# A change to a kernel

A Trainium2 kernel in raw Bass. Each change is traced through the code before it is run; then its result is given, and at the end why.

## The inputs

From the reference program:

~~~python
D_MODEL = 1024
BATCH = 1
SEQ = 256
DEPTH = 2
DEC_BATCH = 8
DEC_SEQ = 8
PAST_LEN = 256
PAGE_SIZE = 128
N_EVEN = (DEPTH + 1) // 2
N_ODD = DEPTH // 2
MOBA_HEADS = 8
MOBA_HEAD_DIM = 64
MOBA_BLOCK = 256
MOBA_TOPK = 3
QUERY_BLOCK = 128
ROPE_THETA = 10000.0
HG_HEADS = 4
HG_DK = 128
HG_DV = 128
HG_CHUNK = 64
LRU_WIDTH = D_MODEL
LRU_HEADS = 4
LRU_BLOCK = LRU_WIDTH // LRU_HEADS
CONV_WIDTH = 4
LRU_C = 8.0
N_GROUPS = 4
EXPERTS_PER_GROUP = 4
N_EXPERTS = N_GROUPS * EXPERTS_PER_GROUP
EXPERT_TOPK = 2
EXPERT_FF = D_MODEL // 2
NORM_EPS = 1e-6
MOBA_WIDTH = MOBA_HEADS * MOBA_HEAD_DIM
HG_KEY_WIDTH = HG_HEADS * HG_DK
HG_VAL_WIDTH = HG_HEADS * HG_DV
EVEN_SPLITS = (MOBA_WIDTH, 2 * MOBA_WIDTH, 3 * MOBA_WIDTH,
               3 * MOBA_WIDTH + HG_KEY_WIDTH,
               3 * MOBA_WIDTH + 2 * HG_KEY_WIDTH,
               3 * MOBA_WIDTH + 2 * HG_KEY_WIDTH + HG_VAL_WIDTH)
EVEN_IN_WIDTH = 3 * MOBA_WIDTH + 2 * HG_KEY_WIDTH + 2 * HG_VAL_WIDTH
~~~

The reference program's inputs, by name, type and shape:

~~~text
x_prompt: float32 [1, 256, 1024]
x_sample: float32 [8, 8, 1024]
c_prompt: float32 [1, 1024]
c_sample: float32 [8, 1024]
cache_k: float32 [1, 20, 128, 8, 64]
cache_v: float32 [1, 20, 128, 8, 64]
state_hgrn: float32 [1, 8, 4, 128, 128]
state_conv: float32 [1, 8, 3, 1024]
state_lru: float32 [1, 8, 1024]
page_table: int32 [8, 2]
ada_w: float32 [2, 1024, 6144]
ada_b: float32 [2, 6144]
norm_mix: float32 [2, 1024]
norm_ffn: float32 [2, 1024]
norm_final: float32 [1024]
w_in_even: float32 [1, 1024, 3584]
w_out_even: float32 [1, 1024, 1024]
hg_lower_bounds: float32 [2, 512]
hg_norm_w: float32 [1, 128]
w_in_odd: float32 [1, 1024, 2048]
conv_w: float32 [1, 4, 1024]
conv_b: float32 [1, 1024]
lru_wa: float32 [1, 4, 256, 256]
lru_ba: float32 [1, 1024]
lru_wx: float32 [1, 4, 256, 256]
lru_bx: float32 [1, 1024]
lru_lambda: float32 [1, 1024]
w_out_odd: float32 [1, 1024, 1024]
router_group_w: float32 [2, 1024, 4]
router_group_b: float32 [2, 4]
router_expert_w: float32 [2, 1024, 16]
router_expert_b: float32 [2, 16]
moe_w1: float32 [2, 16, 1024, 512]
moe_w3: float32 [2, 16, 1024, 512]
moe_w2: float32 [2, 16, 512, 1024]
~~~

## The kernel

This version passes the check below. Parts that the changes do not touch are left out, as marked.

~~~python
from contextlib import ExitStack
import numpy as np
import concourse.bass as bass
from concourse import mybir
P = 128
D = 1024
DT = D // P
NP_TOK, NS_SEQ, S_LEN = 256, 8, 8
NS_TOK = NS_SEQ * S_LEN
T = NP_TOK + NS_TOK
NSEQ = 1 + NS_SEQ
TT = 3
TROWS = (128, 128, 64)
HEADS, DH = 8, 64
PAIRS = HEADS // 2
HG = 4
CH = 8
NCHUNK = T // CH
PAGE = 128
PAST_PAGES = 2
GROUPS, EPG = 4, 4
NE = GROUPS * EPG
FF = 512
FT = FF // P
CONV = 4
N_PHYS = 20
EPS = 1e-6
SCALE = DH ** -0.5
FAR = -1e30
WIN = 72
SLOTS = 128
NOWHERE = 1000.0
PIECE = 4096
RING = 4
ADA_PIECES = 12
ADA_LAGS = 2
ADA_BESIDE = (1, 1, 1, 1, 1, 1, 1, 1, 0, 0)
ADA_HEADS = ADA_PIECES - ADA_LAGS - sum(ADA_BESIDE)
AT_ADA = 0
AT_EVEN = ADA_PIECES
AT_ADA1 = AT_EVEN + 4
AT_QKV = AT_ADA1 + ADA_PIECES - ADA_HEADS
AT_ADA_LATE = AT_QKV + 3
AT_EVEN_OUT = AT_ADA_LATE + ADA_HEADS
AT_MOE = (AT_EVEN_OUT + 2, AT_EVEN_OUT + 2 + 3 * NE + 7)
AT_ODD = AT_MOE[0] + 3 * NE
AT_LRU = AT_ODD + 4
AT_ODD_OUT = AT_LRU + 1
N_PIECES = AT_MOE[1] + 3 * NE
W1, W3, W2 = (0, 2, 5, 8), (1, 4, 7, 10), (3, 6, 9, 11)
assert AT_ODD_OUT + 2 == AT_MOE[1] and N_PIECES % RING == 0 and ADA_PIECES % RING == 0
C_ADAB = 0
C_NMIX = C_ADAB + 96
C_NFFN = C_NMIX + 16
C_NFIN = C_NFFN + 16
C_LB = C_NFIN + 8
C_HGW = C_LB + 8
C_CONVW = C_HGW + 1
C_CONVB = C_CONVW + 32
C_BA = C_CONVB + 8
C_BX = C_BA + 8
C_LAM = C_BX + 8
N_COLS = C_LAM + 8
K_ID = 0
K_COS = K_ID + P
K_SIN = K_COS + TT * DH
K_MP = K_SIN + TT * DH
K_MS = K_MP + 384
K_CM = K_MS + 256
K_RANK = K_CM + 4
K_EPS = K_RANK + 4
K_TRI = K_EPS + 1
K_IOTA = K_TRI + P
K_SGN = K_IOTA + P
K_OFF = K_SGN + NE
N_CONST = K_OFF + NE
ALU = mybir.AluOpType
ACT = mybir.ActivationFunctionType
F32 = mybir.dt.float32
BF16 = mybir.dt.bfloat16
AX = mybir.AxisListType.X
class Chain:
    def __init__(self, eng, sem):
        self.eng, self.sem, self.n, self.it, self.per = eng, sem, 0, None, 0
    def enter(self, it, per):
        self.it, self.per, self.start = it, per, self.n
    def leave(self, trips):
        assert self.n - self.start == self.per, (self.n - self.start, self.per)
        self.n, self.it = self.start + self.per * trips, None
    def __call__(self, ins):
        ins.then_inc(self.sem, 1)
        self.n += 1
        self.eng.wait_ge(self.sem, self.n if self.it is None else self.it * self.per + self.n)
def build(nc, I, O):
    ctx = ExitStack()
    with ctx:
        sems = {}
        def sem(name):
            if name not in sems:
                sems[name] = ctx.enter_context(nc.semaphore(name))
            return sems[name]
        def sb(name, *shape, dt=F32):
            return ctx.enter_context(nc.sbuf_tensor(name, list(shape), dt))
# ... lines 104 to 121 left out
        SCR = 24064
        scr = sb("scr", P, SCR)
        banks = ctx.enter_context(nc.psum_tensor("banks", [P, 8, 512], F32))
        ps = [banks[:, b, :] for b in range(8)]
        sadd = sb("sadd", P, 2, NS_TOK)
        def carve(at, *shape):
            n = int(np.prod(shape))
            assert at + n <= SCR, (at, n)
            v = scr[:, at:at + n]
            if len(shape) == 1:
                return v
            names = "abcd"[:len(shape)]
            return v.rearrange(f"p ({' '.join(names)}) -> p {' '.join(names)}",
                               **{c: s for c, s in zip(names, shape)})
        ident = const[:, K_ID:K_ID + P]
        B = HG * T
# ... lines 138 to 147 left out
        S_END = carve(12 * B, NSEQ, HG, P)
        S_ST = carve(12 * B + NSEQ * 512, 8, HG, P)
# ... lines 150 to 156 left out
        QX = carve(7168, PAIRS, NS_SEQ, 64)
        KV = [carve(at, 2, 2, 512) for at in (9216, 11264, 12 * B, 12 * B + 2048)]
# ... lines 159 to 168 left out
        def mrow(j):
            return (mrow0 if j < ADA_PIECES else mrow1 if j < 2 * ADA_PIECES - ADA_HEADS else mrow2)[:, j % 2, :]
        def ada_bank(j):
            return (j % 2, 2) if j < ADA_PIECES else (4, 5) if j < 2 * ADA_PIECES - ADA_HEADS else (6, 7)
# ... lines 173 to 190 left out
        sel = carve(472, TT, NE)
        fits = carve(520, 16)
        yacc = carve(4840, DT, T)
        cdiag = carve(600, TT, P)
        cb = carve(1000, 2, T)
        sig = carve(1640, 2, T)
        act = carve(2280, 2, FT, T)
        pick0 = carve(600, TT, 4, WIN)
        pick = carve(22400, TT * 4 * WIN // 2).bitcast(BF16)\
            .rearrange("p (t e n) -> p t e n", t=TT, e=4)
        rest = carve(21312, D)
        spread = carve(1464, 2, TT, SLOTS)
        now = carve(2232, 2, TT, 4)
        back = carve(2256, T)
        sg = carve(2576, 2, FT, WIN)
        utok = carve(7400, TT, D)
        uparts = carve(15848, 3 * TT * D // 2).bitcast(BF16).rearrange("p (i t n) -> p i t n", i=3, t=TT)
        acts = carve(10472, 4, FT, SLOTS)
        xe = carve(12520, DT, 4, WIN)
        ye = carve(14824, 2, 512)
        def shift(s):
            l, w = s // 2, s % 2
            return mods[:, l, 24 * w:24 * w + 8, :]
        def gate(s):
            l, w = s // 2, s % 2
            return mods[:, l, 24 * w + 16:24 * w + 24, :]
        block = ctx.enter_context(nc.Block())
        @block.sync
        def _(sp):
            for s in range(RING):
                sp.dma_start(ring[s][:, :], I["w"][s, :, :]).then_inc(sem(f"piece_in{s}"), 16)
            with sp.Fori(1, N_PIECES // RING) as r:
                for s in range(RING):
                    sp.wait_ge(sem(f"piece_used{s}"), r)
                    sp.dma_start(ring[s][:, :], I["w"][r * RING + s, :, :]).then_inc(sem(f"piece_in{s}"), 16)
        @block.gpsimd
        def _(pool):
# ... lines 228 to 248 left out
            def zero(l):
                pool.wait_ge(sem("u_ready"), 2 * l + 2)
                pool.memset(yacc, 0.0).then_inc(sem("zeroed"), 1)
                pool.memset(acts, 0.0).then_inc(sem("zeroed"), 1)
            psteps = Chain(pool, sem("pool_step"))
            def split(l):
                for t, r in enumerate(TROWS):
                    u = rest[0:r, :]
                    if TT * l + t:
                        pool.wait_ge(sem("utok_split"), TT * l + t)
                    pool.wait_ge(sem("utok_ev"), 6 * l + 2 * t + 2)
                    psteps(pool.tensor_tensor(u, utok[0:r, t, :], uparts[0:r, 0, t, :], ALU.subtract))
                    psteps(pool.tensor_copy(uparts[0:r, 1, t, :], u))
                    psteps(pool.tensor_tensor(u, u, uparts[0:r, 1, t, :], ALU.subtract))
                    pool.tensor_copy(uparts[0:r, 2, t, :], u).then_inc(sem("utok_split"), 1)
            pool.wait_ge(sem("kv_stored"), 64)
            zero(0)
# ... lines 266 to 277 left out
        def _(e):
            def loads(*which):
                for name, dst in which:
                    e.dma_start(dst, I[name]).then_inc(sem(f"{name}_in"), 16)
# ... lines 282 to 296 left out
            def router(l):
                for n, (dst, src) in enumerate(((rt[:, :, 4:8], rt[:, :, 0:4]), (rt[:, :, 41:42], rt[:, :, 40:41]))):
                    e.wait_ge(sem("rexp_in"), 2 * l + n + 1)
                    e.activation(dst, src, ACT.Exp).then_inc(sem("rexp_out"), 1)
            def dense(l):
                def expert(n, it=None):
                    for f in range(FT):
                        k = n * FT + f
                        base = 0 if it is None else it * (4 * FT)
                        e.wait_ge(sem(f"h1_ps{l}"), base + k + 1)
                        if it is not None or k >= 2:
                            e.wait_ge(sem(f"h13_used{l}"), base + k - 1)
                        e.activation(sig[:, f % 2, :], ps[2 * (f % 2)][:, 0:T], ACT.Sigmoid)\
                            .then_inc(sem(f"sg_ready{l}"), 1)
                for n in range(4):
                    expert(n)
                with e.Fori(1, 4) as it:
                    for n in range(4):
                        expert(n, it)
            def routed(l):
                def four(it=None):
                    def k(x, per):
                        return x if it is None else it * per + x
                    for d in range(DT):
                        e.wait_ge(sem(f"xe_ps{l}"), k(d + 1, DT))
                        e.copy(xe[:, d, :, :], ps[5 + d % 2][:, 0:4 * WIN].rearrange("p (e n) -> p e n", e=4))\
                            .then_inc(sem(f"xe_ev{l}"), 1)
                    for n in range(4):
                        e.wait_ge(sem(f"h1_ps{l}"), k(n + 1, 4))
                        if it is not None or n >= 2:
                            e.wait_ge(sem(f"act_in{l}"), k(n - 1, 4))
                        e.activation(sg[:, n % 2, :, :], ps[2 + n % 2][:, 0:FT * WIN].rearrange("p (f n) -> p f n", f=FT),
                                     ACT.Sigmoid).then_inc(sem(f"sg_ready{l}"), 1)
                        if n >= 2:
# ... lines 331 to 348 left out
            def ada_row(j, trips=None):
                k = 0 if trips is None else trips * RING
                e.wait_ge(sem("ada_ps"), k + j + 1)
                if trips is not None or j >= 2:
                    e.wait_ge(sem("ada_turned"), k + j - 1)
                e.copy(mrow(j), ps[ada_bank(j)[0]][0:NSEQ, :]).then_inc(sem("ada_row"), 1)
# ... lines 355 to 401 left out
            e.activation(aT, rT, ACT.Exp).then_inc(sem("a_ready"), 1)
            e.activation(t1, rT, ACT.Tanh, scale=-1.0).then_inc(sem("a_ready"), 1)
# ... lines 404 to 412 left out
        def _(pe):
            mm = pe.matmul
            def piece(n, rounds=None):
                v = 16 * (n // RING + 1)
                pe.wait_ge(sem(f"piece_in{n % RING}"), v if rounds is None else rounds * 16 + v)
            gone = []
            def used(n):
                gone.append(n % RING)
            def group(out, pairs, first=True, final=True):
                for i, (a, b) in enumerate(pairs):
                    last = mm(out, a, b, start=(first and i == 0), stop=(final and i == len(pairs) - 1))
                    if gone and i < len(pairs) - 1:
                        last.then_inc(sem(f"piece_used{gone.pop(0)}"), 1)
                return last
            def norm(n):
                for c in range(2):
                    pe.wait_ge(sem("sq_ready"), 2 * n + c + 1)
                for t, rows in enumerate(TROWS):
                    last = group(ps[7][0:rows, t:t + 1],
                                 [(tmp[:, k, P * t:P * t + rows], ones[:, 0:1]) for k in range(DT)])
                last.then_inc(sem("sumsq_ready"), 1)
                pe.wait_ge(sem("rdiag_ready"), n + 1)
                for t, rows in enumerate(TROWS):
                    last = mm(ps[6][:, P * t:P * t + rows], ones[0:rows, :], diag[0:rows, t, 0:rows],
                              start=True, stop=True)
                last.then_inc(sem("rstd_ready"), 1)
            def project(at, src, name, n0=0, src_tiles=DT):
                piece(at)
                for m in range(4):
                    n = n0 + m
                    if n >= 4:
                        pe.wait_ge(sem(f"{name}_ev"), n - 3)
                    last = group(ps[n % 4][:, 0:T],
                                 [(w8[at % RING][:, k, P * m:P * m + P], src[:, k, :]) for k in range(DT)])
                    last.then_inc(sem(f"{name}_ps"), 1)
                used(at)
            pe.wait_ge(sem("cT_in"), 16)
            def ada_product(j, at, trips=None):
                k = 0 if trips is None else trips * RING
                bank = ps[ada_bank(j)[0]]
                piece(at, trips)
                if j >= ADA_PIECES:
                    pe.wait_ge(sem("ada_row"), j)
                elif trips is not None or j >= 2:
                    pe.wait_ge(sem("ada_row"), k + j - 1)
                group(bank[0:NSEQ, :], [(cT[:, kk, :], w8[at % RING][:, kk, :]) for kk in range(DT)])\
                    .then_inc(sem("ada_ps"), 1)
                used(at)
            def ada_turn(j, trips=None):
                k = 0 if trips is None else trips * RING
                pe.wait_ge(sem("ada_row"), k + j + 1)
                if trips is not None or j >= 1:
                    pe.wait_ge(sem("ada_ev"), k + j)
                bank = ps[ada_bank(j)[1]]
                for m in range(4):
                    last = mm(bank[:, NSEQ * m:NSEQ * m + NSEQ], mrow(j)[:, P * m:P * m + P],
                              ident[0:NSEQ, 0:NSEQ], start=True, stop=True)
                last.then_inc(sem("ada_turned"), 1)
# ... lines 471 to 488 left out
            for d in range(CH):
                if d == 1:
                    pe.wait_ge(sem("ada_row"), ADA_PIECES + 1)
                X = (xlag, xlag2)[d % 2]
# ... lines 493 to 500 left out
            def turn(t, which=(0, 1)):
                rows = TROWS[t]
                if t == 0:
                    pe.wait_ge(sem("ktil_ready"), 1)
                for n in which:
                    src = (suf, prj[:, 8:12, :])[n]
                    if 2 * t + n >= 1:
                        pe.wait_ge(sem("turn_ev"), 2 * t + n)
                    for h in range(HG):
                        last = pe.transpose(ps[7][0:rows, P * h:P * h + P], src[:, h, P * t:P * t + rows], ident)
                    last.then_inc(sem("turn_ps"), 1)
# ... lines 512 to 526 left out
            def outputs(G):
                if G < 8:
                    pe.wait_ge(sem("chain"), 2 * G + 2)
                if G >= 1:
                    pe.wait_ge(sem("inter_ev"), G)
                for c in range(4):
                    j = 4 * G + c
                    for h in range(HG):
                        S = S_ST[:, j % 8, h, :] if G < 8 else S_END[:, j - 31, h, :]
                        last = mm(ps[6][:, 32 * h + 8 * c:32 * h + 8 * c + 8], S, prj[:, h, 8 * j:8 * j + 8],
                                  start=True, stop=True)
                last.then_inc(sem("inter_ps"), 1)
# ... lines 539 to 597 left out
            def prompt_scores(h):
                p, e = h // 2, 64 * (h % 2)
                if h >= 2:
                    pe.wait_ge(sem("pmask_done"), h - 1)
                o = ps[h % 2]
                mm(o[:, 0:128], qT[e:e + 64, p, 0:128], kTn[e:e + 64, p, 0:128], start=True, stop=True)
                mm(o[:, 128:384], qT[e:e + 64, p, 128:256], kTn[e:e + 64, p, 0:256], start=True, stop=True)\
                    .then_inc(sem("pscore_ps"), 1)
# ... lines 606 to 670 left out
            def project_out(at, src, name):
                for i in range(2):
                    project(at + i, src, name, 4 * i)
            pe.wait_ge(sem("spv_ev"), 4)
            project_out(AT_EVEN_OUT, mixT, "res0")
            def router(l):
                pe.wait_ge(sem("u_ready"), 2 * l + 2)
                if l == 0:
                    pe.wait_ge(sem("rw_in"), 16)
                    pe.wait_ge(sem("rb_in"), 16)
                for t, rows in enumerate(TROWS):
                    last = group(ps[5][0:rows, 20 * t:20 * t + 20],
                                 [(uT[:, k, P * t:P * t + rows], rw[:, l, k, :]) for k in range(DT)]
                                 + [(ones[0:1, 0:rows], rb[0:1, l, :])])
                last.then_inc(sem("logits_ps"), 1)
            def dense(l):
                def expert(n, it=None):
                    at1, at3, at2 = (AT_MOE[l] + w[n] for w in (W1, W3, W2))
                    r3 = None if it is None else it * 3
                    def k(v, per):
                        return v if it is None else it * (4 * per) + v
                    pe.wait_ge(sem(f"cdiag_ready{l}"), k(n + 1, 1))
                    for t, rows in enumerate(TROWS):
                        last = mm(ps[7][:, P * t:P * t + rows], ones[0:rows, :], cdiag[0:rows, t, 0:rows],
                                  start=True, stop=True)
                    last.then_inc(sem(f"cb_ps{l}"), 1)
                    piece(at1, r3)
                    piece(at3, r3)
                    for f in range(FT):
                        g = FT * n + f
                        if it is not None or g >= 2:
                            pe.wait_ge(sem(f"h13_used{l}"), k(g - 1, FT))
                        for i, at in enumerate((at1, at3)):
                            w = w8[at % RING]
                            last = group(ps[2 * (f % 2) + i][:, 0:T],
                                         [(w[:, kk, P * f:P * f + P], uT[:, kk, :]) for kk in range(DT)])
                            if f == FT - 1:
                                used(at)
                        last.then_inc(sem(f"h1_ps{l}"), 1)
                    piece(at2, r3)
                    pe.wait_ge(sem(f"act_ready{l}"), k(FT * (n + 1), FT))
                    for m in range(DT):
                        g = DT * n + m
                        if it is not None or g >= 3:
                            pe.wait_ge(sem(f"out_ev{l}"), k(g - 2, DT))
                        last = group(ps[4 + m % 3][:, 0:T],
                                     [(w4[at2 % RING][:, f, P * m:P * m + P], act[:, n % 2, f, :]) for f in range(FT)])
                        last.then_inc(sem(f"out_ps{l}"), 1)
                    used(at2)
                for n in range(4):
                    expert(n)
                with pe.Fori(1, 4) as it:
                    for n in range(4):
                        expert(n, it)
                group(ps[7][:, 0:1], [(ones[:, :], ones[:, 0:1])] * 2)
# ... lines 726 to 741 left out
            def routed(l):
                def four(it=None):
                    def k(x, per):
                        return x if it is None else it * per + x
# ... lines 746 to 749 left out
                    if later:
                        pe.wait_ge(sem("utok_split"), TT * (l + 1))
                    else:
                        pe.wait_ge(sem("utok_ev"), 6 * l + 6)
                    for d in range(DT):
                        if later or d >= 2:
                            pe.wait_ge(sem(f"xe_ev{l}"), k(d - 1, DT))
                        last = group(ps[5 + d % 2][:, 0:4 * WIN].rearrange("p (e n) -> p e n", e=4),
                                     [(uparts[0:r, i, t, P * d:P * d + P], pick[0:r, t, :, :])
                                      for t, r in enumerate(TROWS) for i in range(3)] if later else
                                     [(utok[0:r, t, P * d:P * d + P], pick0[0:r, t, :, :]) for t, r in enumerate(TROWS)])
                        last.then_inc(sem(f"xe_ps{l}"), 1)
                    pe.wait_ge(sem(f"xe_ev{l}"), k(DT, DT))
                    def hidden(e, at, bank, name):
                        piece(at, r3)
                        if name == "h1" and (later or e >= 2):
                            pe.wait_ge(sem(f"act_in{l}"), k(e - 1, 4))
                        if name == "h3" and (later or e >= 1):
                            pe.wait_ge(sem(f"act_in{l}"), k(e, 4))
                        for f in range(FT):
                            last = group(ps[bank][:, WIN * f:WIN * f + WIN],
                                         [(w8[at % RING][:, kk, P * f:P * f + P], xe[:, kk, e, :]) for kk in range(DT)])
                        last.then_inc(sem(f"{name}_ps{l}"), 1)
                        used(at)
                    def outputs_of(e):
                        at, pair = at2[e], e // 2
                        piece(at, r3)
                        if e % 2 == 0 and (later or pair >= 1):
                            pe.wait_ge(sem(f"ye_evv{l}"), k(pair, 2))
                            pe.wait_ge(sem(f"ye_eva{l}"), k(pair, 2))
                        pe.wait_ge(sem(f"act_in{l}"), k(e + 1, 4))
                        for half in range(2):
                            last = group(ps[5 + half], [(acts[:, e, f, :], w4[at % RING][:, f, 512 * half:512 * half + 512])
                                                        for f in range(FT)], first=(e % 2 == 0), final=(e % 2 == 1))
                        if e % 2:
                            last.then_inc(sem(f"ye_ps{l}"), 1)
                        used(at)
                    def scatter(pair):
                        pe.wait_ge(sem(f"spread_ready{l}"), k(pair + 1, 2))
                        if later or pair >= 1:
                            pe.wait_ge(sem(f"out_ev{l}"), k(8 * pair - 2, 16))
                        for t, r in enumerate(TROWS):
                            last = group(ps[1][:, P * t:P * t + r], [(spread[0:r, i, t, :], ident[0:r, 0:r]) for i in range(2)])
                        last.then_inc(sem(f"back_ps{l}"), 1)
                        pe.wait_ge(sem(f"ye_evv{l}"), k(pair + 1, 2))
                        pe.wait_ge(sem(f"ye_eva{l}"), k(pair + 1, 2))
                        pe.wait_ge(sem(f"back_ev{l}"), k(pair + 1, 2))
                        for d in range(DT):
                            if d >= 3:
                                pe.wait_ge(sem(f"out_ev{l}"), k(8 * pair + d - 2, 16))
                            elif d < 2 and (later or pair >= 1):
                                pe.wait_ge(sem(f"out_ev{l}"), k(8 * pair + d - 1, 16))
                            mm(ps[(7, 0, 1)[d % 3]][:, 0:T], ye[:, d // 4, P * (d % 4):P * (d % 4) + P], back,
                               start=True, stop=True).then_inc(sem(f"out_ps{l}"), 1)
                    hidden(0, at1[0], 2, "h1")
                    hidden(0, at3[0], 4, "h3")
                    hidden(1, at1[1], 3, "h1")
                    outputs_of(0)
                    hidden(1, at3[1], 4, "h3")
                    hidden(2, at1[2], 2, "h1")
                    outputs_of(1)
                    hidden(2, at3[2], 4, "h3")
                    scatter(0)
                    hidden(3, at1[3], 3, "h1")
                    outputs_of(2)
                    hidden(3, at3[3], 4, "h3")
                    outputs_of(3)
                    scatter(1)
                four()
                with pe.Fori(1, 4) as it:
                    four(it)
            def experts(l):
                slots(l)
                pe.wait_ge(sem("over_ready"), l + 1)
                over = pe.value_load(over_i[0:1, 0:1], min_val=0, max_val=T)
                before = list(gone)
                with pe.If(over > 0):
                    dense(l)
                after = list(gone)
                gone[:] = before
                with pe.Else():
                    routed(l)
                assert gone == after
            norm(1)
            router(0)
            experts(0)
            norm(2)
            pe.wait_ge(sem("u_ready"), 3)
            for i in range(4):
                project(AT_ODD + i, uT, "odd", 4 * i)
            pe.wait_ge(sem("conv_ready"), CONV)
            piece(AT_LRU)
            wl = ring[AT_LRU % RING][:, :].rearrange("p (g h k n) -> p g h k n", g=2, h=4, k=2)
            for m in range(16):
                g, h, j = m // 8, m % 8 // 2, m % 2
                if m >= 4:
                    pe.wait_ge(sem("lru_ev"), m - 3)
                last = group(ps[4 + m % 4][:, 0:T], [(wl[:, g, h, k, P * j:P * j + P], xc[:, 2 * h + k, :]) for k in range(2)])
                last.then_inc(sem("lru_ready"), 1)
            used(AT_LRU)
            pe.wait_ge(sem("odd_mix_ready"), 1)
            project_out(AT_ODD_OUT, xc, "res1")
            norm(3)
            router(1)
            experts(1)
            norm(4)
            assert not gone
        @block.vector
        def _(v):
            step = Chain(v, sem("v_step"))
            tt, ts, stt, cp = v.tensor_tensor, v.tensor_scalar, v.scalar_tensor_tensor, v.tensor_copy
            MUL, ADD, SUB, MAX, MIN, EQ, GE = ALU.mult, ALU.add, ALU.subtract, ALU.max, ALU.min, ALU.is_equal, ALU.is_ge
            def over(ap, n, axis=2):
                s = list(ap.shape)
                return ap.unsqueeze(axis).broadcast_to(s[:axis] + [n] + s[axis:])
            def bt(x):
                return x.rearrange("p (b t) -> p b t", t=S_LEN)
            def bt3(x):
                return x.rearrange("p m (b t) -> p m b t", t=S_LEN)
            def norm_roots(n):
                v.wait_ge(sem("rms_ready"), 2 * n + 2)
                step(v.reciprocal(stat[:, 4:6], stat[:, 0:2]))
                step(v.reciprocal(stat[0:64, 6:7], stat[0:64, 2:3]))
                for t, rows in enumerate(TROWS):
                    last = ts(diag[0:rows, t, :], ident[0:rows, :], stat[0:rows, 4 + t:5 + t], None, MUL)
                last.then_inc(sem("rdiag_ready"), 1)
                v.wait_ge(sem("rstd_ready"), n + 1)
                step(tt(tmp[:, :, :], hT[:, :, :], over(ps[6][:, 0:T], DT, 1), MUL))
            def norm(n):
                if n:
                    norm_roots(n)
                if n == 4:
                    for m in range(DT):
                        last = ts(uT[:, m, :], tmp[:, m, :], cols[:, C_NFIN + m:C_NFIN + m + 1], None, MUL)
                    last.then_inc(sem("y_ready"), 1)
                    return
                for m in range(DT):
                    ts(uT[:, m, 0:NP_TOK], tmp[:, m, 0:NP_TOK], gain[:, n, m, 0:1], shift(n)[:, m, 0:1], MUL, ADD)
                step(tt(bt3(uT[:, :, NP_TOK:T]), bt3(tmp[:, :, NP_TOK:T]), over(gain[:, n, :, 1:NSEQ], S_LEN, 3), MUL))
                tt(bt3(uT[:, :, NP_TOK:T]), bt3(uT[:, :, NP_TOK:T]), over(shift(n)[:, :, 1:NSEQ], S_LEN, 3), ADD)\
                    .then_inc(sem("u_ready"), 1)
            def residual(n, name):
                for m in range(DT):
                    v.wait_ge(sem(f"{name}_ps"), m + 1)
                    src = ps[m % 4]
                    step(tt(bt(sadd[:, m % 2, :]), bt(src[:, NP_TOK:T]), over(gate(n)[:, m, 1:NSEQ], S_LEN), MUL))
                    stt(hT[:, m, 0:NP_TOK], src[:, 0:NP_TOK], gate(n)[:, m, 0:1], hT[:, m, 0:NP_TOK], MUL, ADD)\
                        .then_inc(sem(f"{name}_ev"), 1)
                    last = tt(hT[:, m, NP_TOK:T], hT[:, m, NP_TOK:T], sadd[:, m % 2, :], ADD)
                last.then_inc(sem("h_ready"), 1)
            def top1(src, m, eq, c, oh):
                step(v.tensor_reduce(rt[:, :, m:m + 1], src, AX, MAX))
                step(tt(rt[:, :, eq:eq + 4], src, rt[:, :, m:m + 1].broadcast_to([P, TT, 4]), GE))
                step(tt(rt[:, :, eq:eq + 4], rt[:, :, eq:eq + 4], over(const[:, K_RANK:K_RANK + 4], TT, 1), MUL))
                step(v.tensor_reduce(rt[:, :, c:c + 1], rt[:, :, eq:eq + 4], AX, MAX))
                step(tt(rt[:, :, oh:oh + 4], rt[:, :, eq:eq + 4], rt[:, :, c:c + 1].broadcast_to([P, TT, 4]), EQ))
            def router(l):
                if l == 0:
                    v.wait_ge(sem("kv_stored"), 64)
                step(v.memset(lg, 0.0))
                v.memset(comb[:, :, NE:NE + 4], 0.0)
                v.wait_ge(sem("logits_ps"), l + 1)
                cp(lg[:, 0:2, :], ps[5][:, 0:40].rearrange("p (t n) -> p t n", t=2))
                step(cp(lg[0:64, 2, :], ps[5][0:64, 40:60]))
                top1(lg[:, :, 0:4], 8, 12, 16, 20)
                tt(rt[:, :, 0:4], lg[:, :, 0:4], rt[:, :, 8:9].broadcast_to([P, TT, 4]), SUB).then_inc(sem("rexp_in"), 1)
                for g in range(GROUPS):
                    last = tt(rt[:, :, 24 + 4 * g:28 + 4 * g], lg[:, :, 4 + 4 * g:8 + 4 * g],
                              rt[:, :, 20 + g:21 + g].broadcast_to([P, TT, 4]), MUL)
                step(last)
                step(tt(rt[:, :, 24:32], rt[:, :, 24:32], rt[:, :, 32:40], ADD))
                step(tt(rt[:, :, 44:48], rt[:, :, 24:28], rt[:, :, 28:32], ADD))
                top1(rt[:, :, 44:48], 48, 12, 16, 52)
                step(stt(rt[:, :, 56:60], rt[:, :, 52:56], FAR, rt[:, :, 44:48], MUL, ADD))
                top1(rt[:, :, 56:60], 60, 12, 16, 64)
                tt(rt[:, :, 40:41], rt[:, :, 60:61], rt[:, :, 48:49], SUB).then_inc(sem("rexp_in"), 1)
                v.wait_ge(sem("rexp_out"), 2 * l + 2)
                step(v.tensor_reduce(rt[:, :, 9:10], rt[:, :, 4:8], AX, ADD))
                step(ts(rt[:, :, 10:11], rt[:, :, 41:42], 1.0, None, ADD))
                step(tt(rt[:, :, 10:11], rt[:, :, 10:11], rt[:, :, 9:10], MUL))
                step(v.reciprocal(rt[:, :, 68:69], rt[:, :, 10:11]))
                step(tt(rt[:, :, 69:70], rt[:, :, 68:69], rt[:, :, 41:42], MUL))
                tt(rt[:, :, 52:56], rt[:, :, 52:56], rt[:, :, 68:69].broadcast_to([P, TT, 4]), MUL)
                step(tt(rt[:, :, 64:68], rt[:, :, 64:68], rt[:, :, 69:70].broadcast_to([P, TT, 4]), MUL))
                step(tt(rt[:, :, 72:76], rt[:, :, 52:56], rt[:, :, 64:68], ADD))
                for g in range(GROUPS):
                    last = tt(comb[:, :, 4 * g:4 * g + 4], rt[:, :, 72:76],
                              rt[:, :, 20 + g:21 + g].broadcast_to([P, TT, 4]), MUL)
                step(last)
            def slots(l):
                sgn, off = const[:, K_SGN:K_SGN + NE], const[:, K_OFF:K_OFF + NE]
                slots_ = slot[:, :, 0:NE]
                step(ts(sel, comb[:, :, 0:NE], 0.0, None, ALU.is_gt))
                v.memset(slot, 0.0).then_inc(sem("sel_ready"), 1)
                v.wait_ge(sem("sel_ready"), l + 1)
                v.wait_ge(sem("pos_ps"), l + 1)
                cp(slot[:, 0:2, 0:NE], ps[6][:, 0:2 * NE].rearrange("p (t n) -> p t n", t=2))
                step(cp(slot[0:64, 2, 0:NE], ps[6][0:64, 2 * NE:3 * NE]))
                v.tensor_reduce(fits[0:1, 0:1], ps[6][0:1, 64:64 + NE], AX, MAX)
                v.tensor_reduce(fits[0:1, 4:12], ps[6][0:1, 64:64 + NE].rearrange("p (a b) -> p a b", b=2), AX, ADD)
                step(tt(slots_, slots_, over(sgn, TT, 1), MUL))
                step(v.tensor_reduce(fits[0:1, 1:2], fits[0:1, 4:12], AX, MAX))
                ts(fits[0:1, 0:1], fits[0:1, 0:1], -float(WIN), None, ADD)
                ts(fits[0:1, 1:2], fits[0:1, 1:2], -float(SLOTS), None, ADD)
                step(tt(slots_, slots_, over(off, TT, 1), ADD))
                step(ts(fits[0:1, 2:3], fits[0:1, 0:1], fits[0:1, 1:2], None, MAX))
                step(tt(slots_, slots_, sel, MUL))
                ts(over_i[0:1, 0:1], fits[0:1, 2:3], 0.0, None, MAX).then_inc(sem("over_ready"), 1)
                step(ts(slots_, slots_, -NOWHERE, None, ADD))
            def routed(l):
                link = Chain(v, sem(f"expert_step{l}"))
                iota = const[:, K_IOTA:K_IOTA + SLOTS]
                def picks(after=None):
                    at = slice(0, 4) if after is None else bass.ds(after * 4 + 4, 4)
                    cp(now[:, 0, :, :], slot[:, :, at])
                    link(cp(now[:, 1, :, :], comb[:, :, at]))
                    for e in range(4):
                        w = iota[:, 0:WIN] if e % 2 == 0 else iota[:, SLOTS - WIN:SLOTS]
                        last = tt((pick0 if after is None else pick)[:, :, e, :], over(w, TT, 1), now[:, 0, :, e:e + 1].broadcast_to([P, TT, WIN]), EQ)
                    last.then_inc(sem(f"pick_ready{l}"), 1)
                def four(it=None):
                    def k(x, per):
                        return x if it is None else it * per + x
                    later = it is not None
                    def spread_pair(pair):
                        if later or pair >= 1:
                            v.wait_ge(sem(f"back_ps{l}"), k(pair, 2))
                        for i in range(2):
                            for t, r in enumerate(TROWS):
                                e = 2 * pair + i
                                last = ts(spread[0:r, i, t, :], iota[0:r, :], now[0:r, 0, t, e:e + 1],
                                          now[0:r, 1, t, e:e + 1], EQ, MUL)
                        last.then_inc(sem(f"spread_ready{l}"), 1)
                    def gated(e):
                        lo = 0 if e % 2 == 0 else SLOTS - WIN
                        a, s = acts[:, e, :, lo:lo + WIN], sg[:, e % 2, :, :]
                        h1, h3 = (ps[b][:, 0:FT * WIN].rearrange("p (f n) -> p f n", f=FT) for b in (2 + e % 2, 4))
                        v.wait_ge(sem(f"sg_ready{l}"), k(e + 1, 4))
                        link(tt(s, s, h1, MUL))
                        v.wait_ge(sem(f"h3_ps{l}"), k(e + 1, 4))
                        tt(a, s, h3, MUL).then_inc(sem(f"act_in{l}"), 1)
                    def half_out(pair):
                        v.wait_ge(sem(f"ye_ps{l}"), k(pair + 1, 2))
                        cp(ye[:, 0, :], ps[5][:, :]).then_inc(sem(f"ye_evv{l}"), 1)
                    def gather_out(pair):
                        v.wait_ge(sem(f"back_ps{l}"), k(pair + 1, 2))
                        cp(back, ps[1][:, 0:T]).then_inc(sem(f"back_ev{l}"), 1)
                    def add_out(pair):
                        for d in range(DT):
                            v.wait_ge(sem(f"out_ps{l}"), k(8 * pair + d + 1, 16))
                            tt(yacc[:, d, :], yacc[:, d, :], ps[(7, 0, 1)[d % 3]][:, 0:T], ADD).then_inc(sem(f"out_ev{l}"), 1)
                    spread_pair(0)
                    gated(0)
                    gated(1)
                    half_out(0)
                    gated(2)
                    gather_out(0)
                    add_out(0)
                    spread_pair(1)
                    gated(3)
                    picks(0 if it is None else it)
                    half_out(1)
                    gather_out(1)
                    add_out(1)
                    v.wait_ge(sem(f"out_ev{l}"), k(16, 16))
                picks()
                four()
                with v.Fori(1, 4) as it:
                    link.enter(it - 1, 5)
                    four(it)
                    link.leave(3)
            def experts(l):
                slots(l)
                v.wait_ge(sem("zeroed"), 2 * l + 2)
                v.wait_ge(sem("over_ready"), l + 1)
                full = v.value_load(over_i[0:1, 0:1], min_val=0, max_val=T)
                with v.If(full > 0):
                    dense(l)
                with v.Else():
                    routed(l)
                n = 2 * l + 1
                for m in range(DT):
                    stt(hT[:, m, 0:NP_TOK], yacc[:, m, 0:NP_TOK], gate(n)[:, m, 0:1], hT[:, m, 0:NP_TOK], MUL, ADD)
                step(tt(bt3(yacc[:, :, NP_TOK:T]), bt3(yacc[:, :, NP_TOK:T]), over(gate(n)[:, :, 1:NSEQ], S_LEN, 3), MUL))
                tt(hT[:, :, NP_TOK:T], hT[:, :, NP_TOK:T], yacc[:, :, NP_TOK:T], ADD).then_inc(sem("h_ready"), 1)
            def dense(l):
                step = Chain(v, sem(f"expert_step{l}"))
                def expert(n, it=None):
                    def k(x, per):
                        return x if it is None else it * (4 * per) + x
                    if it is not None or n >= 1:
                        v.wait_ge(sem(f"cb_ps{l}"), k(n, 1))
                    for t, rows in enumerate(TROWS):
                        c = comb[0:rows, t, n:n + 1] if it is None else comb[0:rows, t, bass.ds(it * 4 + n, 1)]
                        last = ts(cdiag[0:rows, t, :], ident[0:rows, :], c, None, MUL)
                    last.then_inc(sem(f"cdiag_ready{l}"), 1)
                    v.wait_ge(sem(f"cb_ps{l}"), k(n + 1, 1))
                    step(cp(cb[:, n % 2, :], ps[7][:, 0:T]))
                    for f in range(FT):
                        v.wait_ge(sem(f"sg_ready{l}"), k(FT * n + f + 1, FT))
                        s, h1, h3 = sig[:, f % 2, :], ps[2 * (f % 2)][:, 0:T], ps[2 * (f % 2) + 1][:, 0:T]
                        a = act[:, n % 2, f, :]
                        step(tt(a, s, h1, MUL))
                        tt(a, a, h3, MUL).then_inc(sem(f"h13_used{l}"), 1)
                        v.wait_ge(sem(f"h13_used{l}"), k(FT * n + f + 1, FT))
                        tt(a, a, cb[:, n % 2, :], MUL).then_inc(sem(f"act_ready{l}"), 1)
                    for m in range(DT):
                        v.wait_ge(sem(f"out_ps{l}"), k(DT * n + m + 1, DT))
                        tt(yacc[:, m, :], yacc[:, m, :], ps[4 + m % 3][:, 0:T], ADD).then_inc(sem(f"out_ev{l}"), 1)
                    v.wait_ge(sem(f"out_ev{l}"), k(DT * (n + 1), DT))
                for n in range(4):
                    expert(n)
                with v.Fori(1, 4) as it:
                    step.enter(it - 1, 4 * (1 + FT))
                    for n in range(4):
                        expert(n, it)
                    step.leave(3)
            v.wait_ge(sem("cols_in"), 16)
            v.wait_ge(sem("const_in"), 16)
            tt(stat[:, 12:16], cols[:, C_LB:C_LB + 4], cols[:, C_LB + 4:C_LB + 8], SUB).then_inc(sem("lb_in"), 1)
            flat_mods = mods[:, :, :, :].rearrange("p l m b -> p (l m) b")
            def ada(j, trips=None):
                at = 4 * j if trips is None else trips * (4 * RING) + 4 * j
                v.wait_ge(sem("ada_turned"), j + 1 if trips is None else trips * RING + (j + 1))
                tt(flat_mods[:, bass.ds(at, 4), :],
                   ps[ada_bank(j)[1]][:, 0:4 * NSEQ].rearrange("p (m b) -> p m b", b=NSEQ),
                   over(cols[:, bass.ds(at + C_ADAB, 4)], NSEQ), ADD).then_inc(sem("ada_ev"), 1)
            def gains(l):
                v.wait_ge(sem("ada_ev"), ADA_PIECES * (l + 1))
                for w in range(2):
                    c = (C_NMIX, C_NFFN)[w] + 8 * l
                    last = stt(gain[:, 2 * l + w, :, :], mods[:, l, 24 * w + 8:24 * w + 16, :], 1.0,
                               over(cols[:, c:c + 8], NSEQ), ADD, MUL)
                step(last)
            for j in range(RING):
                if j == RING - 2:
                    norm_roots(0)
                ada(j)
            with v.Fori(1, ADA_PIECES // RING) as it:
                for j in range(RING):
                    ada(j, it)
            gains(0)
            norm(0)
            for n in range(16):
                v.wait_ge(sem("prj_ps"), n + 1)
                cp(prj[:, n, :], ps[n % 4][:, 0:T]).then_inc(sem("prj_ev"), 1)
            v.wait_ge(sem("lb_ready"), 1)
            v.wait_ge(sem("hsig_ready"), 3)
            v.wait_ge(sem("prj_ev"), 16)
            step(ts(stat[:, 28:32], stat[:, 8:12], -1.0, 1.0, MUL, ADD))
            tt(prj[:, 0:4, :], prj[:, 0:4, :], xlag, MUL)
            tt(prj[:, 12:16, :], prj[:, 12:16, :], wlag[0], MUL)
            for h in range(HG):
                last = ts(prj[:, 4 + h, :], tlag[:, h, :], stat[:, 28 + h:29 + h], stat[:, 8 + h:9 + h], MUL, ADD)
            step(last)
            q_, f_, v_ = prj[:, 0:4, :], prj[:, 4:8, :], prj[:, 8:12, :]
            def c8(x):
                return x.rearrange("p h (c t) -> p (h c) t", t=CH)
            def lag_out(d):
                v.wait_ge(sem("lag_ps"), d + 1)
                s = banks[:, 4 * (d % 2):4 * (d % 2) + 4, 0:NCHUNK * (CH - d)].rearrange("p h (c t) -> p h c t", t=CH - d)
                vals = v_.rearrange("p h (c t) -> p h c t", t=CH)[:, :, :, 0:CH - d]
                dst = (oB if d == 0 else tlag).rearrange("p h (c t) -> p h c t", t=CH)[:, :, :, d:CH]
                last = tt(dst, s, vals, MUL)
                last.then_inc(sem("lag_ev"), 1)
                v.wait_ge(sem("lag_ev"), d + 1)
                if d:
                    step(tt(c8(oB)[:, :, d:CH], c8(oB)[:, :, d:CH], c8(tlag)[:, :, d:CH], ADD))
            step(ts(kf, f_, -1.0, 1.0, MUL, ADD))
            for d in range(CH):
                X, W, W0 = (xlag, xlag2)[d % 2], wlag[d % 2], (wlag[(d + 1) % 2] if d > 1 else kf)
                if d >= 2:
                    v.wait_ge(sem("lag_ps"), d - 1)
                if d == 0:
                    tt(X, q_, kf, MUL).then_inc(sem("xlag_ready"), 1)
                else:
                    step(tt(c8(W)[:, :, d:CH], c8(f_)[:, :, d:CH], c8(W0)[:, :, d - 1:CH - 1], MUL))
                    tt(c8(X)[:, :, d:CH], c8(q_)[:, :, d:CH], c8(W)[:, :, d:CH], MUL).then_inc(sem("xlag_ready"), 1)
                if d >= 1:
                    lag_out(d - 1)
            lag_out(CH - 1)
            cp(c8(pre)[:, :, 0:1], c8(f_)[:, :, 0:1])
            step(v.memset(c8(suf)[:, :, CH - 1:CH], 1.0))
            for i in range(1, CH):
                j = CH - 1 - i
                tt(c8(pre)[:, :, i:i + 1], c8(pre)[:, :, i - 1:i], c8(f_)[:, :, i:i + 1], MUL)
                step(tt(c8(suf)[:, :, j:j + 1], c8(suf)[:, :, j + 1:j + 2], c8(f_)[:, :, j + 1:j + 2], MUL))
            tt(suf, suf, kf, MUL)
            tt(q_, q_, pre, MUL)
            for h in range(HG):
                last = v.memset(S_ST[:, 0, h, :], 0.0)
            last.then_inc(sem("ktil_ready"), 1)
            v.wait_ge(sem("ktil_ready"), 1)
            v.wait_ge(sem("s0_in"), 16)
            def turn(t):
                rows = TROWS[t]
                v.wait_ge(sem("turn_ps"), 2 * t + 1)
                cp(ktok[0:rows, t % 2, :], ps[7][0:rows, :]).then_inc(sem("turn_ev"), 1)
                v.wait_ge(sem("turn_ps"), 2 * t + 2)
                for c in range(4):
                    last = ts(vexp[0:rows, t % 2, c, :], ps[7][0:rows, :], const[0:rows, K_CM + c:K_CM + c + 1], None, MUL)
                last.then_inc(sem("turn_ev"), 1)
            def chain(G):
                for half in range(2):
                    u = 2 * G + half
                    v.wait_ge(sem("upd_ps"), u + 1)
                    for c in (2 * half, 2 * half + 1):
                        j = 4 * G + c
                        if G < 8:
                            if c == 3 and G >= 1:
                                v.wait_ge(sem("inter_ps"), G)
                            elif G >= 2:
                                v.wait_ge(sem("inter_ps"), G - 1)
                        elif c == 0:
                            v.wait_ge(sem("inter_ps"), G + 1)
                        for h in range(HG):
                            S = S_ST[:, j % 8, h, :] if G < 8 else S_END[:, j - 31, h, :]
                            So = (S_END[:, 0, h, :] if j == 31 else S_ST[:, (j + 1) % 8, h, :]) if G < 8 else S
                            U = ps[2 * (u % 2) + h // 2][:, 256 * (h % 2) + P * (c % 2):256 * (h % 2) + P * (c % 2) + P]
                            last = stt(So, S, pre[:, h, 8 * j + 7:8 * j + 8], U, MUL, ADD)
                        if c % 2 == 0:
                            step(last)
                    last.then_inc(sem("chain"), 1)
                    v.wait_ge(sem("chain"), u + 1)
            def inter(G):
                v.wait_ge(sem("inter_ps"), G + 1)
                tt(oB[:, :, 32 * G:32 * G + 32], oB[:, :, 32 * G:32 * G + 32],
                   ps[6][:, 0:128].rearrange("p (h n) -> p h n", h=HG), ADD).then_inc(sem("inter_ev"), 1)
            turn(0)
            ada(ADA_PIECES)
            beside = ADA_PIECES + ADA_LAGS
            for G in range(NCHUNK // 4):
                if G < 8:
                    chain(G)
                if G % 4 == 1 and G // 4 + 1 < TT:
                    turn(G // 4 + 1)
                for _ in range(ADA_BESIDE[G]):
                    ada(beside - 1)
                    beside += 1
                inter(G)
                if G >= 8:
                    chain(G)
            ada(beside - 1)
            v.wait_ge(sem("orms_ready"), 2)
            step(v.reciprocal(stat[:, 32:40], stat[:, 16:24]))
            step(v.reciprocal(stat[0:64, 40:44], stat[0:64, 24:28]))
            for t, rows in enumerate(TROWS):
                for h in range(HG):
                    c = 32 + 4 * t + h
                    last = ts(odiag[0:rows, t, h, :], ident[0:rows, :], stat[0:rows, c:c + 1], None, MUL)
            last.then_inc(sem("odiag_ready"), 1)
            v.wait_ge(sem("orstd_ready"), 1)
            step(stt(tlag, oB, cols[:, C_HGW:C_HGW + 1], banks[:, 0:4, 0:T], MUL, MUL))
            tt(mixT[:, 4:8, :], tlag, prj[:, 12:16, :], MUL).then_inc(sem("hgrn_done"), 1)
            v.wait_ge(sem("hgrn_done"), 1)
            v.memset(QX, 0.0)
            for n in range(9):
                t, rows = n % 3, TROWS[n % 3]
                v.wait_ge(sem("qkv_ps"), n + 1)
                src = ps[n % 6][0:rows, :]
                if n >= 6:
                    cp(vtok[0:rows, t, :], src).then_inc(sem("qkv_ev"), 1)
                    continue
                x = src.rearrange("p (h d) -> p h d", d=DH)
                a = rt1[0:rows, :].rearrange("p (h d) -> p h d", d=DH)
                b = rt2[0:rows, :].rearrange("p (h d) -> p h d", d=DH)
                cos = const[0:rows, K_COS + DH * t:K_COS + DH * t + DH]
                sin = const[0:rows, K_SIN + DH * t:K_SIN + DH * t + DH]
                tt(a, x, over(cos, HEADS, 1), MUL)
                tt(b[:, :, 0:32], x[:, :, 32:64], over(sin[:, 0:32], HEADS, 1), MUL)
                step(tt(b[:, :, 32:64], x[:, :, 0:32], over(sin[:, 32:64], HEADS, 1), MUL))
                dst = (qtok, ktk)[n // 3][0:rows, t, :]
                tt(dst, rt1[0:rows, :], rt2[0:rows, :], ADD).then_inc(sem("qkv_ev"), 1)
                v.wait_ge(sem("qkv_ev"), n + 1)
            for n in range(9, 15):
                w, t = (n - 9) // 3, n % 3
                rows = TROWS[t]
                v.wait_ge(sem("qkv_ps"), n + 1)
                cp(qkT[:, w, :, P * t:P * t + rows], ps[n % 6][:, :].rearrange("p (a n) -> p a n", a=4)[:, :, 0:rows])\
                    .then_inc(sem("qkv_ev"), 1)
            v.wait_ge(sem("qkv_ev"), 15)
            for p in range(PAIRS):
                for e in range(2):
                    last = cp(QX[64 * e:64 * e + 64, p, :, 16 * p + 8 * e:16 * p + 8 * e + 8],
                              bt(qkT[64 * e:64 * e + 64, 0, p, NP_TOK:T]))
            last.then_inc(sem("qx_ready"), 1)
            def prompt_front(h):
                s = sm[:, h % 2, :]
                v.wait_ge(sem("pscore_ps"), h + 1)
                x = sc[:, h % 2, :]
                stt(x, ps[h % 2][:, 0:384], SCALE, const[:, K_MP:K_MP + 384], MUL, ADD).then_inc(sem("pmask_done"), 1)
                v.wait_ge(sem("pmask_done"), h + 1)
                v.tensor_reduce(s[:, 2:3], x[:, 0:128], AX, MAX)
                step(v.tensor_reduce(s[:, 3:4], x[:, 128:384], AX, MAX))
                ts(s[:, 0:2], s[:, 2:4], -1.0, None, MUL).then_inc(sem("pmax_ready"), 1)
            def prompt_scale(h):
                s, x = sm[:, h % 2, :], sc[:, h % 2, :]
                v.wait_ge(sem("pexp_ready"), 2 * h + 2)
                step(v.reciprocal(s[:, 6:8], s[:, 4:6]))
                ts(x[:, 0:128], x[:, 0:128], s[:, 6:7], None, MUL)
                ts(x[:, 128:384], x[:, 128:384], s[:, 7:8], None, MUL).then_inc(sem("p_ready"), 1)
            def prompt_turned(h):
                v.wait_ge(sem("pT_ps"), h + 1)
                if h >= 2:
                    v.wait_ge(sem("ppv_ps"), h - 1)
                cp(pT[:, h % 2, :], ps[2 + h % 2][:, 0:384]).then_inc(sem("pT_ready"), 1)
            def prompt_out(p):
                v.wait_ge(sem("ppv_ps"), 2 * p + 2)
                cp(mixT[:, p, 0:NP_TOK], ps[4 + p % 2][:, 0:NP_TOK]).then_inc(sem("ppv_ev"), 1)
# ... lines 1259 to 1271 left out
            def sample_front(s):
                m, x = sm[:, s % 2, :], sc[:, s % 2, 0:320]
                v.wait_ge(sem("sscore_ps"), s + 1)
                ts(x[:, 0:256], ps[s % 2][:, 0:256], SCALE, None, MUL)
                stt(x[:, 256:320], ps[s % 2][:, 256:320], SCALE, const[:, K_MS + 64 * s:K_MS + 64 * s + 64], MUL, ADD)\
                    .then_inc(sem("smask_done"), 1)
                v.wait_ge(sem("smask_done"), s + 1)
                step(v.tensor_reduce(m[:, 2:3], x, AX, MAX))
                ts(m[:, 0:1], m[:, 2:3], -1.0, None, MUL).then_inc(sem("smax_ready"), 1)
# ... lines 1281 to 1309 left out
            L = [lsp[:, i, :] for i in range(6)]
# ... lines 1311 to 1337 left out
            v.wait_ge(sem("odd_ev"), 16)
            c = float(np.sqrt(2.0 / np.pi))
            step(tt(t1, gT, gT, MUL))
            step(ts(t1, t1, 0.044715 * c, c, MUL, ADD))
# ... lines 1342 to 1363 left out
            v.wait_ge(sem("a_ready"), 1)
            step(tt(hs, aT, aT, MUL))
            v.wait_ge(sem("a_ready"), 2)
# ... lines 1367 to 1385 left out
_OUTS = {"yT": (P, DT, T), "k": (T, 512), "v": (T, 512), "hgrn": (P, NSEQ, HG, P),
         "convT": (P, DT, NSEQ, 3), "lruT": (P, DT, NSEQ)}
def shape_constants():
    f = np.float32
    K = np.zeros((P, N_CONST), f)
# ... lines 1391 to 1393 left out
    pos = np.concatenate([np.arange(NP_TOK), np.tile(PAST_PAGES * PAGE + np.arange(S_LEN), NS_SEQ)]).astype(f)
# ... lines 1395 to 1418 left out
def kernel(**a):
# ... lines 1420 to 1422 left out
    def feat(x):
        return np.ascontiguousarray(x.reshape(x.shape[0], -1, P).transpose(2, 1, 0))
    def columns(x):
        return x.reshape(-1, P).T
    def pieces(w, n):
        k = w.shape[0] // P
        return w.reshape(k, P, -1, n).transpose(2, 1, 0, 3).reshape(-1, P, k * n)
# ... lines 1430 to 1457 left out
    I = {k[3:]: nc.dram_tensor(k, x.shape, mybir.dt.from_np(x.dtype), kind="ExternalInput").ap() for k, x in arrays.items()}
    O = {k: nc.dram_tensor(f"out_{k}", s, F32, kind="ExternalOutput").ap() for k, s in _OUTS.items()}
# ... lines 1460 to 1466 left out
    C = np.ascontiguousarray
# ... lines 1468 to 1472 left out
~~~

## The check

Each version is built for the chip and then run in the instruction-level simulator with its race detector on. The run must end, and the outputs must be finite and agree with the reference within bounds. A version can fail by a data race, a semaphore race, a deadlock, NaN or inf, wrong values, a read of memory that it has not written, or a refusal by the build. The simulator fills memory that was never written with NaN and refuses most reads of bytes that still belong to an earlier tile.

## Change 1, to the kernel above

~~~diff
--- before.py
+++ after.py
@@ -949,7 +949,7 @@
                 v.tensor_reduce(fits[0:1, 4:12], ps[6][0:1, 64:64 + NE].rearrange("p (a b) -> p a b", b=2), AX, ADD)
                 step(tt(slots_, slots_, over(sgn, TT, 1), MUL))
                 step(v.tensor_reduce(fits[0:1, 1:2], fits[0:1, 4:12], AX, MAX))
-                ts(fits[0:1, 0:1], fits[0:1, 0:1], -float(WIN), None, ADD)
+                ts(fits[0:1, 0:1], fits[0:1, 0:1], -float(10), None, ADD)
                 ts(fits[0:1, 1:2], fits[0:1, 1:2], -float(SLOTS), None, ADD)
                 step(tt(slots_, slots_, over(off, TT, 1), ADD))
                 step(ts(fits[0:1, 2:3], fits[0:1, 0:1], fits[0:1, 1:2], None, MAX))
~~~

### Trace

1. One hunk, in Vector `slots(l)`. The constant added to `fits[0:1, 0:1]` goes from -72 to -10. It reaches `fits[0:1, 2:3]`, then `over_i`, then the branch `over > 0`. No shape, bank, semaphore or operand kind changes. WIN itself stays 72 everywhere else.

2. What value results? `fits[0:1, 0:1]` is the MAX over 16 entries of ps[6], by its use the per-expert token counts. The matmul that forms them lies in PE `slots`, left out. With T = 320 tokens and two picks each there are 640 picks, a mean of 40 per expert, so the maximum is at least 40. `ts(over_i..., 0.0, None, MAX)` then gives at least 30 in both layers. It is at most 320 - 10 = 310, inside `max_val=T`. The dense branch is taken in both layers, and mixed branches cannot occur.

3. Is dense the same mathematics? It runs every expert over all 320 tokens, weights by `cb`, the broadcast of the `comb` column, and adds into `yacc`. Unselected weights are zero. The columns are n = 0..3, then `bass.ds(it * 4 + n, 1)` = 4..15 for trips 1 to 3. All 16 are covered, without any window limit.

4. Do the scratch buffers overlap? `cdiag` 600..984, `cb` 1000..1640, `sig` 1640..2280, `act` 2280..4840 (2\*4\*320 = 2560), `yacc` 4840..7400 and `utok` from 7400. They are disjoint, and `sel`/`fits` end at 536. `yacc` is zeroed before `v.wait_ge(sem("zeroed"), 2 * l + 2)` passes.

5. Can the ring of four stall in dense order? Relative pieces are consumed 0,1,3 / 2,4,6 / 5,7,9 / 8,10,11. Piece 6 needs 2 used, and that is signalled by the first matmul of the h3 group at f = 3, before `piece(at2)`. Piece 9 needs 5 used, again released inside the same expert. Pieces 10 and 11 need 6 and 7, already used. Across a trip, 12 needs 8 and 13 needs 9. The pending release of 11 is popped by the next trip's first h1 group, and piece 15 is waited on only later. After the last trip the two-matmul dummy group on ps[7] pops it. `r3 = it * 3` adds 48 per trip, three loads per slot. No stall.

6. Hidden banks. Group g waits `h13_used` >= g - 1, so bank pair 2\*(f%2) is free: g = 2 waits 1, and trip 1, g = 0 waits 15 of 16. Scalar waits the same count before rewriting `sig`, which Vector read under `step` before that increment. Scalar and Vector read a bank in turn, through `sg_ready`.

7. Output banks, a suspicion: expert 1, m = 0 writes bank 4 on `out_ev` >= 6, while bank 4's last reader is g = 6, needing 7. PE first waits `act_ready` >= 8, however, and Vector begins expert 1 only after `out_ev` >= 8. The order holds through that wait. The same chain protects `act[:, n % 2]`.

8. `cdiag` and ps[7]: Vector rewrites `cdiag` after `cb_ps` >= n. PE rewrites ps[7] after `cdiag_ready` for the next expert, issued after `step(cp(cb...))`. The dummy group follows the last `act_ready` wait, hence after the last ps[7] read.

9. Vector chain: expert makes 1 + 4 = 5 steps, four make 20, matching `step.enter(it - 1, 4 * (1 + FT))`. Trip 1 waits 21..40, trip 3 ends at 80. The same-engine reads of `a` go through `step` and `h13_used`, a semaphore wait being one of the cures that the Trainium skill (VectorE: DVE Perf Modes) names for a same-engine read after write. `yacc` is re-added only after `out_ev` reaches DT*(n+1).

10. Other semaphores: the names carry `l`, so layer 1 starts from zero. `utok_ev` and `utok_split` are global. Their producers, the later Pool calls and the Scalar branch calls are in lines left out, as are the PE lines of `slots`. Whether token-turn evacuations are ordered before dense writes to banks 0 to 3 cannot be read here.

11. Weighing: the edit lowers a threshold that selects a fallback, and a lower threshold never sends oversized groups to the windowed path. The riskiest new access is the reuse of bank 4 across experts, closed by `pe.wait_ge(sem(f"act_ready{l}"), k(FT * (n + 1), FT))`. The residual risk is a race around the unseen token turns. The forecast is a pass, at greater run time.

Verdict before the run: it passes the check (chance of passing: 87 in 100).

### Result

The version failed with a data race.

~~~text
RaceCondition: Single-core race (core 0)
WRITE(scr) without proper synchronization with prior op WRITE(scr) which is Pool instruction #58, but this WRITE is only synchronized with Pool instructions through #57.
Prior Instruction I-382 :  PL TensorCopy wait:S[pool_step]>=9 out=[dt.bfloat16@scr_set+39888:[[48128, 64], [1, 1024]]] in=[dt.float32@scr_set+21312:[[24064, 64], [1, 1024]]]  update:S[utok_split]++1
Current Instruction I-9178 : DVE TensorTensor wait:S[a_ready]>=1 out=[dt.float32@scr_set+18136:[[24064, 128], [1, 2560]]] in=[dt.float32@scr_set+13016:[[24064, 128], [1, 2560]], dt.float32@scr_set+13016:[[24064, 128], [1, 2560]]] op=AluOpType.mult  update:S[v_step]++1
~~~

## Trying a fix

Pool I-382, waiting `pool_step` >= 9, is `split(0)`'s last copy: `uparts[0:64, 2, 2, :]` starts at bf16 31696 + 6144 + 2048 = 39888, or fp32 19944 to 20456 of `scr`. Vector I-9178, waiting `a_ready` >= 1, is `step(tt(hs, aT, aT, MUL))` and writes 18136 to 20696 over it. I-382 increments `utok_split`. Among the printed lines outside Pool, only PE `routed` waits for `utok_split` to reach `TT * (l + 1)`; its `xe` matmuls carry that order to Vector. The changed constant -10 selects `dense`, which never consumes the split or waits for it. Every dense layer must therefore wait for all three splits before its scratch is reused. The end of Vector's `dense` precedes `h_ready`, so later stages inherit the order without holding up any expert.

~~~diff
--- before.py
+++ after.py
@@ -1065,4 +1065,5 @@
                         expert(n, it)
                     step.leave(3)
+                v.wait_ge(sem("utok_split"), TT * (l + 1))
             v.wait_ge(sem("cols_in"), 16)
             v.wait_ge(sem("const_in"), 16)
~~~

The wait needs 3 in layer 0 and 6 in layer 1, exactly three increments per split, and Pool's last split also follows its `utok_ev` wait. Layer 1's increments come after `u_ready`, so they follow layer 0's wait. No step count or space changes. A deadlock is unlikely because I-382 already ran on this path without consuming dense results, as far as printed. The remaining risk is another unordered access in left-out mixer lines or in layer 1. Chance of passing: 85 in 100.

The patched version passed the check.

The run confirms the wait and reports no second fault; the patched version was not run on a chip. It cures the fault and keeps the change. The split may still overlap the experts, but Vector's `hT` update now waits for it, although that update does not touch `uparts`. PE's `dense` could hold the wait instead. That `u_ready` precedes layer 1's increments, and that every later stage inherits the order, rests partly on left-out lines.

## Why change 1 failed

The deciding rule is the check's: a write must be ordered after an earlier write to the same bytes, and the Trainium skill's overview calls unsynchronized concurrent access a real hazard. Before the change, PE's wait in `routed` reached Vector through `xe_ps`, `xe_ev` and `h3_ps`. The Vector write comes only after all 16 dense experts of layer 0, so whether a chip would corrupt data is unclear; the version was not run on one.

The trace in hindsight. Step 10 went wrong. It named `utok_split` and said that the producers "are in lines left out". The producer `split` is printed, and so is its only printed consumer outside Pool, the wait in PE's `routed`. The question asked was whether token-turn evacuations precede dense writes to banks 0 to 3. The question needed was who waits for Pool's last copy once `routed` is skipped.

Step 4 stopped its map at "`utok` from 7400" and compared the dense buffers only with their neighbours. `uparts` starts at 15848 and spans 3\*3\*1024/2 = 4608 columns, and later phases reuse `scr`. Listing the waits that live only in the abandoned branch would have shown that nothing printed orders Pool's final copies before later Vector writes.

Step 11 therefore named the bank 4 reuse as the riskiest access, though step 7 closes it correctly. Step 2 was also wrong in its upper bound. The value `fits[0:1, 2:3]` is the larger of `fits[0:1, 0:1]` and the pair term `fits[0:1, 1:2]`. Two experts of a pair can together hold up to 640 picks, so the pair term alone can reach 640 - 128 = 512, above `max_val=T`. The bound of 310 covers only the first term. The lower bound of 30, which selects the dense branch, stands, and the change does not touch the pair term.

To carry over. When a change steers a run into another branch, list the waits that only the abandoned branch performs for work that other engines still do. Check that the reads and writes of that work are ordered before another engine reuses the memory.
